# Hybrid trunk: gated FFNs, SSD plus forgetting attention, gated linear recurrence

A Trainium2 kernel in Tile, and a series of changes to it. Each change is traced through the code, then its result is given.

The kernel runs six phases over 256 tokens held as two tiles `xs`: four gated feed-forward phases, one phase that joins a state-space branch with forgetting attention, and one gated linear recurrence. Each phase walks a static plan; `prepare` loads weight slabs by DMA into `raw`, splits each into an F32R `hi` and `lo` pair, and `mm3` or `out_step` sums three products in PSUM. PSUM is four `rot` banks for projections and transposes and four `side` banks for inner matmuls, the hybrid phase's inner transposes and the output accumulators. A pool per phase, `mp`, lies beside the resident pools, and the hybrid phase opens `sd` and later `fx` inside it. Tile derives every semaphore from the tiles that instructions read and write, and a slot is reused once its earlier tile's readers are done.

## The inputs

The reference program's inputs, by name, type and shape:

~~~text
x: float32 [1, 256, 1024]
norm_g: float32 [2, 6, 1024]
ffn_w_in: float32 [2, 2, 1024, 5632]
ffn_w_out: float32 [2, 2, 2816, 1024]
hyb_w_in: float32 [1, 1024, 5656]
ssm_conv_w: float32 [1, 4, 1536]
ssm_conv_b: float32 [1, 1536]
ssm_dt_bias: float32 [1, 16]
ssm_a_log: float32 [1, 16]
ssm_d: float32 [1, 16]
ssm_norm_g: float32 [1, 1024]
fox_b_f: float32 [1, 8]
hyb_w_out: float32 [1, 2048, 1024]
rec_w_in: float32 [1, 1024, 2048]
rec_conv_w: float32 [1, 4, 1024]
rec_conv_b: float32 [1, 1024]
rec_w_a: float32 [1, 8, 128, 128]
rec_b_a: float32 [1, 1024]
rec_w_x: float32 [1, 8, 128, 128]
rec_b_x: float32 [1, 1024]
rec_lambda: float32 [1, 1024]
rec_w_out: float32 [1, 1024, 1024]
~~~

## The kernel

This version passes the check below.

~~~python
from contextlib import ExitStack
import concourse.bass as bass
import concourse.tile as tile
from concourse import mybir
from concourse.masks import make_causal_mask, make_identity, make_upper_triangular
from concourse._compat import with_exitstack
F32 = mybir.dt.float32
F32R = mybir.dt.float32r
AF = mybir.ActivationFunctionType
ALU = mybir.AluOpType
AX = mybir.AxisListType
PSUM = bass.MemoryType.PSUM
P = 128
NT = 2
DM = 1024
KT = DM // P
DFF = 2816
NF = DFF // P
HEADS = 16
FOX = 8
EPS = 1e-6
NEG = -1e30
SLAB = 1024
NA = 3
DEFER_FFN = 7
DEFER_MIX = 5
LOOKAHEAD = 6
def ffn_plan(ph):
    plan = [("A", ph, f, t) for t in range(NT) for f in range(NA)]
    pend, late = list(range(NA)), []
    def out(f):
        plan.append(("O", ph, f, 0))
        if f < NF - DEFER_FFN:
            plan.append(("O", ph, f, 1))
        else:
            late.append(f)
    for f in range(NA, NF):
        plan.append(("B", ph, f))
        for _ in range(2 if len(pend) > 1 else 1):
            out(pend.pop(0))
        pend.append(f)
    while len(pend) > 1:
        out(pend.pop(0))
    for f in late[:2]:
        plan.append(("O", ph, f, 1))
    plan.append(("O", ph, NF - 1, 0))
    plan.append(("END", ph, 0))
    for f in late[2:] + [NF - 1]:
        plan.append(("O", ph, f, 1))
    plan.append(("END", ph, 1))
    return plan
def out_plan(ph, n):
    plan = []
    for k in range(n):
        plan.append(("O", ph, k, 0))
        if k < n - DEFER_MIX:
            plan.append(("O", ph, k, 1))
    plan.append(("END", ph, 0))
    for k in range(n - DEFER_MIX, n):
        plan.append(("O", ph, k, 1))
    plan.append(("END", ph, 1))
    return plan
def hyb_plan(ph):
    plan = []
    for t in range(NT):
        plan += [("V", ph, c, t) for c in range(3)] + [("DTF", ph, t)]
    plan += [("V", ph, 3, t) for t in range(NT)] + [("GATES", ph)]
    plan += [("XBC", ph, c) for c in (8, 9, 10, 11, 0, 1, 2, 3, 4, 5, 6, 7)]
    plan += [("SSD", ph, 0)]
    plan += [("Z", ph, c) for c in range(4)] + [("SSM", ph, 0), ("SSD", ph, 1)]
    plan += [("Z", ph, c) for c in range(4, 8)] + [("SSM", ph, 1)]
    for h in range(FOX):
        plan += [("Q", ph, h), ("K", ph, h), ("FOX", ph, h)]
    return plan + out_plan(ph, 16)
def rec_plan(ph):
    plan = [("RA", ph, c, t) for t in range(NT) for c in range(3)]
    plan += [("RG", ph, n) for n in range(6)]
    plan += [("RX", ph, n) for n in (6, 7)] + [("RG", ph, 6), ("RG", ph, 7)]
    plan += [("GATE", ph, n) for n in range(8)]
    return plan + out_plan(ph, 8)
def slabs_of(op):
    kind, ph = op[0], op[1]
    if kind in ("A", "B", "V", "RA"):
        return [(kind if kind in ("V", "RA") else "I", ph, op[2], j) for j in range(2)]
    if kind in ("XBC", "Z", "Q", "K", "RX", "GATE"):
        return [(kind, ph, op[2])]
    if kind == "O":
        return [("O", ph, op[2])]
    return []
PHASES = (("ffn", 0, 0), ("hyb", 0), ("ffn", 0, 1), ("ffn", 1, 0), ("rec", 0), ("ffn", 1, 1))
@with_exitstack
def hybrid_trunk(ctx: ExitStack, tc: tile.TileContext, x_in, norm_g, ffn_in, ffn_out,
                 hyb_cols, hyb_v, hyb_dtf, conv_s, bias_dtf, a_log, d_rep, ssm_g, hyb_out,
                 rec_a, rec_cols, rec_vec, rec_wa, rec_wx, rec_out, out):
    nc = tc.nc
    pe, act, dve, pool, sp = nc.tensor, nc.scalar, nc.vector, nc.gpsimd, nc.sync
    const = ctx.enter_context(tc.tile_pool(name="const", bufs=1))
    res = ctx.enter_context(tc.tile_pool(name="res", bufs=1))
    rawp = ctx.enter_context(tc.tile_pool(name="rawp", bufs=1))
    wp = ctx.enter_context(tc.tile_pool(name="wp", bufs=1))
    work = ctx.enter_context(tc.tile_pool(name="work", bufs=1))
    psr = ctx.enter_context(tc.tile_pool(name="psr", bufs=4, space=PSUM))
    psa = ctx.enter_context(tc.tile_pool(name="psa", bufs=4, space=PSUM))
    def rot():
        return psr.tile([P, 512], F32, name="rot")
    def side():
        return psa.tile([P, 512], F32, name="side")
    xs = []
    for t in range(NT):
        xt = res.tile([P, DM], F32, name=f"x{t}")
        sp.dma_start(xt, x_in[t * P:(t + 1) * P, :])
        xs.append(xt)
    ident = const.tile([P, P], F32, name="ident")
    make_identity(nc, ident)
    plans = []
    for ph, what in enumerate(PHASES):
        plans.append({"ffn": ffn_plan, "hyb": hyb_plan, "rec": rec_plan}[what[0]](ph))
    order, where = [], {}
    for plan in plans:
        for op in plan:
            for key in slabs_of(op):
                if key not in where:
                    where[key] = len(order)
                    order.append(key)
    def slab_src(key):
        kind, ph = key[0], key[1]
        what = PHASES[ph]
        if kind == "I":
            return ffn_in[what[1], what[2], key[2], key[3]]
        if kind == "O":
            if what[0] == "ffn":
                return ffn_out[what[1], what[2], key[2]]
            return (hyb_out if what[0] == "hyb" else rec_out)[key[2]]
        if kind == "V":
            return hyb_v[key[2], key[3]]
        if kind == "RA":
            return rec_a[key[2], key[3]]
        if kind == "Z":
            return hyb_cols[key[2]]
        if kind == "XBC":
            return hyb_cols[8 + key[2]]
        if kind == "Q":
            return hyb_cols[20 + key[2]]
        if kind == "K":
            return hyb_cols[28 + key[2]]
        if kind == "RX":
            return rec_cols[key[2] - 6]
        return rec_cols[2 + key[2]]
    split, ready = {}, [0]
    pools = {}
    def prepare(n):
        while ready[0] < min(n, len(order)):
            key = order[ready[0]]
            if key[0] == "O" and key[1] not in pools:
                break
            ready[0] += 1
            raw = rawp.tile([P, SLAB], F32, name="raw", bufs=4)
            sp.dma_start(raw, slab_src(key))
            late = key[0] == "O" and PHASES[key[1]][0] == "ffn"
            from_, n_ = (pools[key[1]], 14) if late else (wp, 16)
            hi = from_.tile([P, SLAB], F32R, name="w", bufs=n_)
            lo = from_.tile([P, SLAB], F32R, name="w", bufs=n_)
            act.copy(hi, raw)
            dve.tensor_tensor(lo, raw, hi.bitcast(F32), op=ALU.subtract)
            split[key] = (hi, lo)
    def slabs(op):
        keys = slabs_of(op)
        if keys:
            prepare(max(where[k] for k in keys) + 1 + LOOKAHEAD)
        return [split[k] for k in keys]
    def mm3(ps, pairs):
        n = 3 * len(pairs)
        i = 0
        for lh, ll, rh, rl in pairs:
            for a, b in ((lh, rh), (lh, rl), (ll, rh)):
                pe.matmul(ps, lhsT=a, rhs=b, start=i == 0, stop=i == n - 1)
                i += 1
    def split_to(hi, lo, src):
        act.copy(hi, src)
        dve.tensor_tensor(lo, src, hi.bitcast(F32), op=ALU.subtract)
    powers = const.tile([P, 2], F32, name="powers")
    dve.memset(powers[:, 0:1], -0.5)
    dve.memset(powers[:, 1:2], 0.5)
    def rstd_of(dst, ms, weight):
        pool.tensor_scalar(dst, ms[:, 0:1], ms[:, 1:2], EPS / weight ** 2, op0=ALU.add, op1=ALU.add)
        pool.tensor_tensor(dst, dst, powers[:, 0:1], op=ALU.pow)
    state = {}
    def g_tile(l, j, name):
        g = work.tile([P, DM], F32, name=name, bufs=1)
        sp.dma_start(g, norm_g[l, j:j + 1, :].broadcast_to([P, DM]))
        return g
    def mean_square(src_halves, weight):
        ms = work.tile([P, 2], F32, name="ms", bufs=4)
        for h, src in enumerate(src_halves):
            junk = work.tile([P, 512], F32, name="junk", bufs=1)
            act.activation(junk, src, func=AF.Square, scale=1.0 / (32.0 * weight), accum_out=ms[:, h:h + 1])
        return ms
    def pre_norm(t, xT):
        xt = xs[t]
        ms = mean_square([xt[:, 0:512], xt[:, 512:1024]], 1.0)
        r = work.tile([P, 1], F32, name="r", bufs=4)
        rstd_of(r, ms, 1.0)
        for h in range(2):
            cols = slice(h * 512, (h + 1) * 512)
            xn = work.tile([P, 512], F32, name="xn", bufs=2)
            dve.scalar_tensor_tensor(xn, xt[:, cols], r, state["g_pre"][:, cols], op0=ALU.mult, op1=ALU.mult)
            ps = rot()
            for k in range(4):
                pe.transpose(ps[:, k * P:(k + 1) * P], xn[:, k * P:(k + 1) * P], ident)
            pv = ps.rearrange("p (k c) -> p k c", k=4)
            split_to(xT[0][:, 4 * h:4 * h + 4, t * P:(t + 1) * P], xT[1][:, 4 * h:4 * h + 4, t * P:(t + 1) * P], pv)
    def new_xT():
        return [res.tile([P, KT, NT * P], F32R, name=f"xT{j}") for j in range(2)]
    def finish(t, acc, weight, last):
        xt = xs[t]
        with tc.high_priority():
            ms = mean_square(acc, weight)
            r = work.tile([P, 1], F32, name="r", bufs=4)
            rstd_of(r, ms, weight)
            for h in range(2):
                cols = slice(h * 512, (h + 1) * 512)
                hg = work.tile([P, 512], F32, name="hg", bufs=2)
                dve.tensor_tensor(hg, acc[h], state["g_post"][:, cols], op=ALU.mult)
                dve.scalar_tensor_tensor(xt[:, cols], hg, r, xt[:, cols], op0=ALU.mult, op1=ALU.add)
                if last:
                    sp.dma_start(out[t * P:(t + 1) * P, cols], xt[:, cols])
            if not last:
                if t == 0:
                    state["xT_next"] = new_xT()
                pre_norm(t, state["xT_next"])
    gsrc = [(0, 0), (0, 2), (0, 4), (1, 0), (1, 2), (1, 4)]
    state["g_pre"] = g_tile(0, 0, "g_pre")
    xT = new_xT()
    for t in range(NT):
        pre_norm(t, xT)
    def out_step(acc, k, t, n, act_hl, w_hl):
        cols = slice(t * P, (t + 1) * P)
        for h in range(2):
            wc = slice(h * 512, (h + 1) * 512)
            i = 0
            for a, b in ((0, 0), (0, 1), (1, 0)):
                pe.matmul(acc[h], lhsT=act_hl[a][:, cols], rhs=w_hl[b][:, wc],
                          start=k == 0 and i == 0, stop=k == n - 1 and i == 2)
                i += 1
    def b_tile(ps, xT, w_hl):
        wh, wl = w_hl
        mm3(ps, [(wh[:, k * P:(k + 1) * P], wl[:, k * P:(k + 1) * P], xT[0][:, k, :], xT[1][:, k, :])
                 for k in range(KT)])
    def a_tile(ps, xT, t, s, n=256):
        cols = slice(t * P, (t + 1) * P)
        pairs = []
        for k in range(KT):
            hi, lo = s[k // 4]
            c = slice((k % 4) * n, (k % 4 + 1) * n)
            pairs.append((xT[0][:, k, cols], xT[1][:, k, cols], hi[:, c], lo[:, c]))
        mm3(ps, pairs)
    def run_ffn(ph, plan, xT, weight, hid):
        n_hid = max(DEFER_FFN, NA) + 3
        hidden, accs = {}, {}
        def hidden_tile(f):
            if f not in hidden:
                hidden[f] = [hid.tile([P, NT * P], F32R, name="hid", bufs=2 * n_hid) for _ in range(2)]
            return hidden[f]
        for op in plan:
            kind = op[0]
            s = slabs(op)
            if kind == "A":
                f, t = op[2], op[3]
                ps = rot()
                a_tile(ps[:, 0:256], xT, t, s)
                sg = hid.tile([P, 256], F32, name="sg", bufs=3)
                act.activation(sg[:, 0:P], ps[:, 0:P], func=AF.Silu)
                dve.tensor_tensor(sg[:, P:256], sg[:, 0:P], ps[:, P:256], op=ALU.mult)
                pt = rot()
                pe.transpose(pt[:, 0:P], sg[:, P:256], ident)
                ht = hidden_tile(f)
                cols = slice(t * P, (t + 1) * P)
                split_to(ht[0][:, cols], ht[1][:, cols], pt[:, 0:P])
            elif kind == "B":
                f = op[2]
                pg, pu = rot(), rot()
                for ps, off in ((pg, 0), (pu, P)):
                    pairs = []
                    for k in range(KT):
                        hi, lo = s[k // 4]
                        c = slice((k % 4) * 256 + off, (k % 4) * 256 + off + P)
                        pairs.append((hi[:, c], lo[:, c], xT[0][:, k, :], xT[1][:, k, :]))
                    mm3(ps[:, 0:256], pairs)
                sg = hid.tile([P, 256], F32, name="sg", bufs=3)
                act.activation(sg, pg[:, 0:256], func=AF.Silu)
                h32 = hid.tile([P, 256], F32, name="h32", bufs=2)
                dve.tensor_tensor(h32, sg, pu[:, 0:256], op=ALU.mult)
                ht = hidden_tile(f)
                split_to(ht[0], ht[1], h32)
            elif kind == "O":
                f, t = op[2], op[3]
                if t not in accs:
                    accs[t] = [side(), side()]
                out_step(accs[t], f, t, NF, hidden[f], s[0])
            else:
                finish(op[2], accs[op[2]], weight, ph == len(PHASES) - 1)
    upper = const.tile([P, P], F32, name="upper")
    make_upper_triangular(nc, upper, val=1.0, diag=True)
    ones = const.tile([P, P], F32, name="ones")
    dve.memset(ones, 1.0)
    mask3 = const.tile([P, 3 * P], F32, name="mask3")
    dve.memset(mask3, 0.0)
    make_causal_mask(nc, mask3[:, 0:P], mask_val=NEG)
    make_causal_mask(nc, mask3[:, 2 * P:3 * P], mask_val=NEG)
    def small(src, shape, name):
        t_ = const.tile(shape, F32, name=name)
        act.dma_start(t_, src)
        return t_
    def softplus(dst, u, n, pool_):
        e, z, s = (pool_.tile([P, n], F32, name=f"sp{j}") for j in range(3))
        dve.scalar_tensor_tensor(e, u, -1.0, u, op0=ALU.mult, op1=ALU.max)
        act.activation(e, e, func=AF.Exp, scale=-1.0)
        dve.tensor_scalar(z, e, 2.0, None, op0=ALU.add)
        dve.reciprocal(z, z)
        dve.tensor_tensor(z, z, e, op=ALU.mult)
        dve.tensor_tensor(s, z, z, op=ALU.mult)
        dve.tensor_scalar(e, s, 1.0 / 17.0, None, op0=ALU.mult)
        for c in (15, 13, 11, 9, 7, 5, 3):
            dve.scalar_tensor_tensor(e, e, 1.0 / c, s, op0=ALU.add, op1=ALU.mult)
        dve.scalar_tensor_tensor(e, e, 1.0, z, op0=ALU.add, op1=ALU.mult)
        dve.tensor_scalar(s, u, 0.0, None, op0=ALU.max)
        dve.scalar_tensor_tensor(dst, e, 2.0, s, op0=ALU.mult, op1=ALU.add)
    def conv(ps, wts, dst, pool_):
        act.activation(dst, ps, func=AF.Identity, scale=wts[:, 3:4], bias=wts[:, 4:5])
        for j in (2, 1, 0):
            s = 3 - j
            dve.scalar_tensor_tensor(dst[:, s:256], ps[:, 0:256 - s], wts[:, j:j + 1], dst[:, s:256],
                                     op0=ALU.mult, op1=ALU.add)
    def run_hyb(ph, plan, xT, mp):
        cw = mp.tile([P, 12, 5], F32, name="cw")
        act.dma_start(cw, conv_s)
        dve.tensor_scalar(cw, cw, 0.5, None, op0=ALU.mult)
        dsk = mp.tile([P, 8], F32, name="dsk")
        act.dma_start(dsk, d_rep)
        gs = mp.tile([P, 8], F32, name="gs")
        act.dma_start(gs, ssm_g)
        bias = mp.tile([P, 24], F32, name="bias")
        act.dma_start(bias, bias_dtf.broadcast_to([P, 24]))
        am = mp.tile([P, HEADS], F32, name="am")
        act.dma_start(am, a_log.broadcast_to([P, HEADS]))
        act.activation(am, am, func=AF.Exp)
        wd = mp.tile([P, KT, 24], F32, name="wd")
        act.dma_start(wd, hyb_dtf)
        wdh, wdl = mp.tile([P, KT, 24], F32R, name="wdh"), mp.tile([P, KT, 24], F32R, name="wdl")
        split_to(wdh, wdl, wd)
        v = [mp.tile([P, DM], F32, name=f"v{t}") for t in range(NT)]
        u = mp.tile([P, NT, 24], F32, name="u")
        xc = mp.tile([P, 8, 256], F32, name="xc")
        bc = mp.tile([P, 4, 256], F32, name="bc")
        y = mp.tile([P, 8, 256], F32, name="y")
        dt = mp.tile([P, NT, 24], F32, name="dt")
        d = mp.tile([P, NT, 24], F32, name="d")
        d0f = mp.tile([P, 24], F32, name="d0f")
        cs = mp.tile([P, 64], F32, name="cs")
        dec = mp.tile([P, HEADS], F32, name="dec")
        csT = mp.tile([24, 256], F32, name="csT")
        rows = tc.dram_tile([24, 256], F32, name="rows")
        sd_pool = tc.tile_pool(name="sd", bufs=1)
        sd = sd_pool.__enter__()
        cbm = sd.tile([P, 4, P], F32, name="cbm")
        btok = sd.tile([P, 2, P], F32, name="btok")
        X = [sd.tile([P, DM], F32, name=f"X{t}") for t in range(NT)]
        dX = sd.tile([P, DM], F32, name="dX")
        st = sd.tile([P, DM], F32, name="st")
        heads, accs, qk, fx = {}, {}, {}, []
        def gates():
            fcol = slice(HEADS, HEADS + FOX)
            dve.tensor_scalar(u[:, :, fcol], u[:, :, fcol], -1.0, None, op0=ALU.mult)
            softplus(dt.rearrange("p t c -> p (t c)"), u.rearrange("p t c -> p (t c)"), NT * 24, mp)
            for t in range(NT):
                dve.scalar_tensor_tensor(d[:, t, 0:HEADS], dt[:, t, 0:HEADS], -1.0, am, op0=ALU.mult, op1=ALU.mult)
            dve.tensor_scalar(d[:, :, fcol], dt[:, :, fcol], -1.0, None, op0=ALU.mult)
            dve.memset(d0f[:, 0:HEADS], 0.0)
            dve.tensor_copy(d0f[:, fcol], d[:, 0, fcol])
            ps = side()
            pe.matmul(ps[:, 0:24], lhsT=upper, rhs=d[:, 0, :], start=True, stop=True)
            pe.matmul(ps[:, 24:48], lhsT=upper, rhs=d[:, 1, :], start=True, stop=False)
            pe.matmul(ps[:, 24:48], lhsT=ones, rhs=d0f, start=False, stop=True)
            pe.matmul(ps[:, 48:64], lhsT=ones, rhs=d[:, 0, 0:HEADS], start=True, stop=True)
            dve.tensor_copy(cs, ps[:, 0:64])
            dve.tensor_tensor(dec, cs[:, 48:64], cs[:, 0:HEADS], op=ALU.subtract)
            act.activation(dec, dec, func=AF.Exp)
            pt = side()
            pe.matmul(pt[0:24, 0:P], lhsT=d[:, 0, :], rhs=upper, start=True, stop=True)
            pe.matmul(pt[0:24, P:256], lhsT=d[:, 1, :], rhs=upper, start=True, stop=False)
            pe.matmul(pt[0:24, P:256], lhsT=d0f, rhs=ones, start=False, stop=True)
            dve.tensor_copy(csT, pt[0:24, 0:256])
            act.dma_start(rows, csT)
        def after_conv_bc():
            ps = side()
            for t in range(NT):
                for g in range(2):
                    c = slice(t * P, (t + 1) * P)
                    j = 2 * t + g
                    pe.matmul(ps[:, j * P:(j + 1) * P], lhsT=bc[:, g, c], rhs=bc[:, 2 + g, c], start=True, stop=True)
            dve.tensor_tensor(cbm, ps.rearrange("p (j c) -> p j c", j=4),
                              upper.unsqueeze(1).broadcast_to([P, 4, P]), op=ALU.mult)
            pb = side()
            for g in range(2):
                pe.transpose(pb[:, g * P:(g + 1) * P], bc[:, g, 0:P], ident)
            act.copy(btok, pb[:, 0:256].rearrange("p (g c) -> p g c", g=2))
        def ssd(g):
            hs = slice(8 * g, 8 * g + 8)
            xcols = slice(512 * g, 512 * g + 512)
            for t in range(NT):
                px = side()
                for j in range(4):
                    pe.transpose(px[:, j * P:(j + 1) * P], xc[:, 4 * g + j, t * P:(t + 1) * P], ident)
                dve.tensor_tensor(X[t][:, xcols].rearrange("p (h c) -> p h c", h=8), px.rearrange("p (h c) -> p h c", h=8),
                                  dt[:, t, hs].unsqueeze(2).broadcast_to([P, 8, 64]), op=ALU.mult)
            dve.tensor_tensor(dX[:, xcols].rearrange("p (h c) -> p h c", h=8), X[0][:, xcols].rearrange("p (h c) -> p h c", h=8),
                              dec[:, hs].unsqueeze(2).broadcast_to([P, 8, 64]), op=ALU.mult)
            pst = side()
            pe.matmul(pst, lhsT=btok[:, g, :], rhs=dX[:, xcols], start=True, stop=True)
            act.copy(st[:, xcols], pst)
            for q in range(2):
                h0 = 8 * g + 4 * q
                ca = sd.tile([P, 4, 256], F32, name="ca", bufs=1)
                act.dma_start(ca, rows[h0:h0 + 4, :].rearrange("h t -> (h t)").unsqueeze(0).broadcast_to([P, 4 * 256]))
                gm = []
                for t in range(NT):
                    m = sd.tile([P, 4, P], F32, name="gm", bufs=3)
                    for j in range(4):
                        dve.tensor_scalar(m[:, j, :], ca[:, j, t * P:(t + 1) * P], cs[:, 24 * t + h0 + j:24 * t + h0 + j + 1], 0.0,
                                          op0=ALU.subtract, op1=ALU.min)
                    act.activation(m, m, func=AF.Exp)
                    dve.tensor_tensor(m, m, cbm[:, 2 * t + g, :].unsqueeze(1).broadcast_to([P, 4, P]), op=ALU.mult)
                    gm.append(m)
                ce = sd.tile([P, 4, P], F32, name="ce", bufs=1)
                act.activation(ce, ca[:, :, P:256], func=AF.Exp)
                dve.tensor_tensor(ce, ce, bc[:, 2 + g, P:256].unsqueeze(1).broadcast_to([P, 4, P]), op=ALU.mult)
                for jj in range(2):
                    c = 4 * g + 2 * q + jj
                    py = side()
                    for k in range(2):
                        h, j = h0 + 2 * jj + k, 2 * jj + k
                        r, hc = slice(64 * k, 64 * k + 64), slice(64 * h, 64 * h + 64)
                        pe.matmul(py[r, 0:P], lhsT=X[0][:, hc], rhs=gm[0][:, j, :], start=True, stop=True)
                        pe.matmul(py[r, P:256], lhsT=X[1][:, hc], rhs=gm[1][:, j, :], start=True, stop=False)
                        pe.matmul(py[r, P:256], lhsT=st[:, hc], rhs=ce[:, j, :], start=False, stop=True)
                    dve.scalar_tensor_tensor(y[:, c, :], xc[:, c, :], dsk[:, c:c + 1], py[:, 0:256], op0=ALU.mult, op1=ALU.add)
        def ssm(g):
            tot = mp.tile([P, 256], F32, name="tot", bufs=2)
            for j in range(4):
                c = 4 * g + j
                if j == 0:
                    act.activation(tot, y[:, c, :], func=AF.Square)
                else:
                    sq = mp.tile([P, 256], F32, name="sq", bufs=2)
                    act.activation(sq, y[:, c, :], func=AF.Square)
                    dve.tensor_tensor(tot, tot, sq, op=ALU.add)
            ps = side()
            pe.matmul(ps[:, 0:256], lhsT=ones, rhs=tot, start=True, stop=True)
            rr = mp.tile([P, 256], F32, name="rr", bufs=2)
            dve.tensor_scalar(rr, ps[:, 0:256], 1.0 / 512.0, 4.0 * EPS, op0=ALU.mult, op1=ALU.add)
            pool.tensor_tensor(rr, rr, powers[:, 0:1].broadcast_to([P, 256]), op=ALU.pow)
            for j in range(4):
                c = 4 * g + j
                dve.scalar_tensor_tensor(y[:, c, :], y[:, c, :], gs[:, c:c + 1], rr, op0=ALU.mult, op1=ALU.mult)
        def fox(h):
            qT, kT = qk.pop(("Q", h)), qk.pop(("K", h))
            ps = side()
            pe.matmul(ps[:, 0:P], lhsT=qT[:, 0:P], rhs=kT[:, 0:P], start=True, stop=True)
            pe.matmul(ps[:, P:3 * P], lhsT=qT[:, P:256], rhs=kT, start=True, stop=True)
            cumf = fx[0].tile([P, 256], F32, name="cumf", bufs=3)
            act.dma_start(cumf, rows[HEADS + h:HEADS + h + 1, :].broadcast_to([P, 256]))
            m = fx[0].tile([P, 3 * P], F32, name="m", bufs=2)
            c0, c1 = HEADS + h, 24 + HEADS + h
            dve.scalar_tensor_tensor(m[:, 0:P], mask3[:, 0:P], cs[:, c0:c0 + 1], cumf[:, 0:P], op0=ALU.add, op1=ALU.subtract)
            dve.scalar_tensor_tensor(m[:, P:3 * P], mask3[:, P:3 * P], cs[:, c1:c1 + 1], cumf, op0=ALU.add, op1=ALU.subtract)
            dve.scalar_tensor_tensor(m, ps[:, 0:3 * P], 128.0 ** -0.5, m, op0=ALU.mult, op1=ALU.add)
            mx, sm = mp.tile([P, 2], F32, name="mx", bufs=2), mp.tile([P, 2], F32, name="sm", bufs=2)
            parts = (slice(0, P), slice(P, 3 * P))
            for t, c in enumerate(parts):
                dve.tensor_reduce(mx[:, t:t + 1], m[:, c], axis=AX.X, op=ALU.max, negate=True)
                act.activation(m[:, c], m[:, c], func=AF.Exp, bias=mx[:, t:t + 1], accum_out=sm[:, t:t + 1])
            dve.reciprocal(sm, sm)
            for t, c in enumerate(parts):
                dve.tensor_scalar(m[:, c], m[:, c], sm[:, t:t + 1], None, op0=ALU.mult)
            pt = side()
            for j in range(3):
                pe.transpose(pt[:, j * P:(j + 1) * P], m[:, j * P:(j + 1) * P], ident)
            pT = fx[0].tile([P, 3 * P], F32, name="pT", bufs=2)
            act.copy(pT, pt[:, 0:3 * P])
            hc = slice(h * P, (h + 1) * P)
            po = side()
            pe.matmul(po[:, 0:P], lhsT=v[0][:, hc], rhs=pT[:, 0:P], start=True, stop=True)
            pe.matmul(po[:, P:256], lhsT=v[0][:, hc], rhs=pT[:, P:2 * P], start=True, stop=False)
            pe.matmul(po[:, P:256], lhsT=v[1][:, hc], rhs=pT[:, 2 * P:3 * P], start=False, stop=True)
            heads[8 + h] = [fx[0].tile([P, 256], F32R, name="o", bufs=16) for _ in range(2)]
            split_to(heads[8 + h][0], heads[8 + h][1], po[:, 0:256])
        for op in plan:
            kind = op[0]
            s = slabs(op)
            if kind == "V":
                c, t = op[2], op[3]
                ps = rot()
                a_tile(ps[:, 0:256], xT, t, s)
                act.copy(v[t][:, c * 256:(c + 1) * 256], ps[:, 0:256])
            elif kind == "DTF":
                t = op[2]
                tt = slice(t * P, (t + 1) * P)
                ps = rot()
                mm3(ps[:, 0:24], [(xT[0][:, k, tt], xT[1][:, k, tt], wdh[:, k, :], wdl[:, k, :]) for k in range(KT)])
                dve.tensor_tensor(u[:, t, :], ps[:, 0:24], bias, op=ALU.add)
            elif kind == "GATES":
                gates()
            elif kind == "XBC":
                c = op[2]
                ps = rot()
                b_tile(ps[:, 0:256], xT, s[0])
                h = mp.tile([P, 256], F32, name="hc", bufs=2)
                th = mp.tile([P, 256], F32, name="th", bufs=2)
                conv(ps[:, 0:256], cw[:, c, :], h, mp)
                act.activation(th, h, func=AF.Tanh)
                dve.scalar_tensor_tensor(xc[:, c, :] if c < 8 else bc[:, c - 8, :], th, 1.0, h, op0=ALU.add, op1=ALU.mult)
                if c == 11:
                    after_conv_bc()
            elif kind == "SSD":
                ssd(op[2])
            elif kind == "Z":
                c = op[2]
                ps = rot()
                b_tile(ps[:, 0:256], xT, s[0])
                th = mp.tile([P, 256], F32, name="th", bufs=2)
                act.activation(th, ps[:, 0:256], func=AF.Tanh, scale=0.5)
                sz = mp.tile([P, 256], F32, name="sz", bufs=3)
                dve.scalar_tensor_tensor(sz, th, 1.0, ps[:, 0:256], op0=ALU.add, op1=ALU.mult)
                dve.tensor_tensor(y[:, c, :], y[:, c, :], sz, op=ALU.mult)
            elif kind == "SSM":
                ssm(op[2])
                if op[2] == 1:
                    sd_pool.__exit__(None, None, None)
                    fx_pool = tc.tile_pool(name="fx", bufs=1)
                    fx.append(fx_pool.__enter__())
            elif kind in ("Q", "K"):
                ps = rot()
                b_tile(ps[:, 0:256], xT, s[0])
                qk[(kind, op[2])] = fx[0].tile([P, 256], F32, name="qk", bufs=4)
                act.copy(qk[(kind, op[2])], ps[:, 0:256])
            elif kind == "FOX":
                fox(op[2])
            elif kind == "O":
                k, t = op[2], op[3]
                if k not in heads:
                    heads[k] = [fx[0].tile([P, 256], F32R, name="os", bufs=4) for _ in range(2)]
                    split_to(heads[k][0], heads[k][1], y[:, k, :])
                if t not in accs:
                    accs[t] = [side(), side()]
                out_step(accs[t], k, t, 16, heads[k], s[0])
            else:
                finish(op[2], accs[op[2]], 1.0, False)
        fx_pool.__exit__(None, None, None)
    def run_rec(ph, plan, xT, mp):
        rv = mp.tile([P, 8, 8], F32, name="rv")
        act.dma_start(rv, rec_vec)
        wa, wx = mp.tile([P, 8, P], F32, name="wa"), mp.tile([P, 8, P], F32, name="wx")
        act.dma_start(wa, rec_wa)
        act.dma_start(wx, rec_wx)
        hb = mp.tile([P, 8, 2], F32, name="hb")
        dve.tensor_scalar(hb, rv[:, :, 5:7], 0.5, None, op0=ALU.mult)
        lm, ls = mp.tile([P, 8], F32, name="lm"), mp.tile([P, 8], F32, name="ls")
        dve.tensor_scalar(lm, rv[:, :, 7], -1.0, None, op0=ALU.mult)
        softplus(ls, lm, 8, mp)
        dve.tensor_scalar(ls, ls, -4.0, None, op0=ALU.mult)
        xr = mp.tile([P, 6, 256], F32, name="xr")
        hs = mp.tile([P, 8, 256], F32, name="hs")
        prod, accs = {}, {}
        def lru(n, src):
            c = mp.tile([P, 256], F32, name="c", bufs=3)
            conv(src, rv[:, n, :], c, mp)
            pr, pi = side(), side()
            pe.matmul(pr[:, 0:256], lhsT=wa[:, n, :], rhs=c, start=True, stop=True)
            pe.matmul(pi[:, 0:256], lhsT=wx[:, n, :], rhs=c, start=True, stop=True)
            r = mp.tile([P, 256], F32, name="r", bufs=2)
            i = mp.tile([P, 256], F32, name="i", bufs=2)
            act.activation(r, pr[:, 0:256], func=AF.Tanh, scale=0.5, bias=hb[:, n, 0:1])
            act.activation(i, pi[:, 0:256], func=AF.Tanh, scale=0.5, bias=hb[:, n, 1:2])
            dve.tensor_scalar(r, r, 1.0, ls[:, n:n + 1], op0=ALU.add, op1=ALU.mult)
            a = mp.tile([P, 256], F32, name="a", bufs=2)
            act.activation(a, r, func=AF.Exp)
            act.activation(r, r, func=AF.Tanh, scale=-1.0)
            b = mp.tile([P, 256], F32, name="b", bufs=2)
            dve.tensor_scalar(b, r, 1.0, None, op0=ALU.add)
            dve.reciprocal(b, b)
            dve.scalar_tensor_tensor(b, r, 0.5, b, op0=ALU.mult, op1=ALU.mult)
            pool.tensor_tensor(b, b, powers[:, 1:2].broadcast_to([P, 256]), op=ALU.pow)
            dve.scalar_tensor_tensor(i, i, 1.0, c, op0=ALU.add, op1=ALU.mult)
            dve.tensor_tensor(b, b, i, op=ALU.mult)
            dve.tensor_tensor_scan(hs[:, n, :], a, b, 0.0, op0=ALU.mult, op1=ALU.add)
        for op in plan:
            kind = op[0]
            s = slabs(op)
            if kind == "RA":
                c, t = op[2], op[3]
                ps = rot()
                a_tile(ps[:, 0:256], xT, t, s)
                xa = mp.tile([P, 256], F32, name="xa", bufs=2)
                act.copy(xa, ps[:, 0:256])
                pt = rot()
                for j in range(2):
                    pe.transpose(pt[:, j * P:(j + 1) * P], xa[:, j * P:(j + 1) * P], ident)
                act.copy(xr[:, 2 * c:2 * c + 2, t * P:(t + 1) * P], pt[:, 0:256].rearrange("p (j c) -> p j c", j=2))
            elif kind == "RG":
                if op[2] < 6:
                    lru(op[2], xr[:, op[2], :])
            elif kind == "RX":
                ps = rot()
                b_tile(ps[:, 0:256], xT, s[0])
                lru(op[2], ps[:, 0:256])
            elif kind == "GATE":
                n = op[2]
                ps = rot()
                b_tile(ps[:, 0:256], xT, s[0])
                ge = mp.tile([P, 256], F32, name="ge", bufs=2)
                act.activation(ge, ps[:, 0:256], func=AF.Gelu_apprx_tanh)
                dve.tensor_tensor(ge, ge, hs[:, n, :], op=ALU.mult)
                prod[n] = [mp.tile([P, 256], F32R, name="pr", bufs=16) for _ in range(2)]
                split_to(prod[n][0], prod[n][1], ge)
            elif kind == "O":
                k, t = op[2], op[3]
                if t not in accs:
                    accs[t] = [side(), side()]
                out_step(accs[t], k, t, 8, prod[k], s[0])
            else:
                finish(op[2], accs[op[2]], 1.0, False)
    def run(ph, xT):
        what = PHASES[ph]
        l, j = gsrc[ph]
        state["g_post"] = g_tile(l, j + 1, "g_post")
        if ph + 1 < len(PHASES):
            state["g_pre"] = g_tile(gsrc[ph + 1][0], gsrc[ph + 1][1], "g_pre")
        with tc.tile_pool(name=f"ph{ph}", bufs=1) as mp:
            pools[ph] = mp
            if what[0] == "ffn":
                run_ffn(ph, plans[ph], xT, 0.5, mp)
            elif what[0] == "hyb":
                run_hyb(ph, plans[ph], xT, mp)
            else:
                run_rec(ph, plans[ph], xT, mp)
        return state.get("xT_next")
    for ph in range(len(PHASES)):
        xT = run(ph, xT)
_OUT = (256, 1024)
def _arrays(inp):
    import numpy as np
    a = {k: np.asarray(v) for k, v in inp.items()}
    c = np.ascontiguousarray
    L = a["ffn_w_in"].shape[0]
    w = a["ffn_w_in"].reshape(L, 2, 2, 4, P, 2, NF, P)
    ffn_in = c(w.transpose(0, 1, 6, 2, 4, 3, 5, 7)).reshape(L, 2, NF, 2, P, SLAB)
    ffn_out = a["ffn_w_out"].reshape(L, 2, NF, P, DM)
    hw = a["hyb_w_in"][0]
    def cols(m):
        n = m.shape[1] // P
        return c(m.reshape(KT, P, n, P).transpose(2, 1, 0, 3)).reshape(n, P, SLAB)
    def wide(m):
        n = m.shape[1] // 256
        return c(m.reshape(2, 4, P, n, 256).transpose(3, 0, 2, 1, 4)).reshape(n, 2, P, SLAB)
    z, xbc, dt, q, k, v, f = np.split(hw, np.cumsum([1024, 1536, 16, 1024, 1024, 1024]), axis=1)
    rw = a["rec_w_in"][0]
    chan = lambda m, n: m.reshape(-1, n, P).transpose(2, 1, 0)
    return {
        "x": a["x"].reshape(256, DM),
        "norm_g": a["norm_g"],
        "ffn_in": ffn_in,
        "ffn_out": ffn_out,
        "hyb_cols": np.concatenate([cols(z), cols(xbc), cols(q), cols(k)]),
        "hyb_v": wide(v),
        "hyb_dtf": np.concatenate([dt, f], axis=1).reshape(KT, P, 24).transpose(1, 0, 2),
        "conv_s": np.concatenate([chan(a["ssm_conv_w"][0], 12), chan(a["ssm_conv_b"][0][None], 12)], axis=2),
        "bias_dtf": np.concatenate([a["ssm_dt_bias"], a["fox_b_f"]], axis=1),
        "a_log": a["ssm_a_log"],
        "d_rep": chan(np.repeat(a["ssm_d"][0], 64)[None], 8)[:, :, 0],
        "ssm_g": chan(a["ssm_norm_g"], 8)[:, :, 0],
        "hyb_out": a["hyb_w_out"][0].reshape(16, P, DM),
        "rec_a": wide(rw[:, 1024:1792]),
        "rec_cols": np.concatenate([cols(rw[:, 1792:]), cols(rw[:, :1024])]),
        "rec_vec": np.concatenate([chan(a["rec_conv_w"][0], 8)] + [chan(a[n], 8) for n in
                                  ("rec_conv_b", "rec_b_a", "rec_b_x", "rec_lambda")], axis=2),
        "rec_wa": a["rec_w_a"][0].transpose(1, 0, 2),
        "rec_wx": a["rec_w_x"][0].transpose(1, 0, 2),
        "rec_out": a["rec_w_out"][0].reshape(8, P, DM),
    }
def kernel(**inputs):
    import numpy as np
    import concourse.bacc as bacc
    from concourse.bass_utils import run_bass_kernel_spmd
    nc = bacc.Bacc("TRN2", target_bir_lowering=False, num_devices=1)
    arrays, args = {}, []
    for name, a in _arrays(inputs).items():
        a = np.ascontiguousarray(a)
        arrays[f"in_{name}_dram"] = a
        args.append(nc.dram_tensor(f"in_{name}_dram", a.shape, mybir.dt.from_np(a.dtype), kind="ExternalInput").ap())
    args.append(nc.dram_tensor("out_0_dram", _OUT, F32, kind="ExternalOutput").ap())
    with tile.TileContext(nc) as tc:
        hybrid_trunk(tc, *args)
    r = run_bass_kernel_spmd(nc, [arrays], core_ids=[0])
    return r.results[0]["out_0_dram"].reshape(1, 256, 1024)
~~~

## The check

Each version is built for the chip and then run in the instruction-level simulator with its race detector on. The run must end, and the outputs must be finite and agree with the reference within bounds. A version can fail by a data race (a PSUM bank conflict among them), a semaphore race, a deadlock, NaN or inf, wrong values, a read of memory that it has not written, or a refusal by the build. The simulator fills memory that was never written with NaN and refuses most reads of bytes that still belong to an earlier tile. Tile gives a tile its slot at its first write; tiles of one tag take their slots in the order in which the code first writes them, while other ready work may be reordered; a deadlock over slots is found when the kernel is built.

## Change 1, to the kernel above

~~~diff
--- before.py
+++ after.py
@@ -455,13 +455,19 @@
                     act.activation(sq, y[:, c, :], func=AF.Square)
                     dve.tensor_tensor(tot, tot, sq, op=ALU.add)
             ps = side()
-            pe.matmul(ps[:, 0:256], lhsT=ones, rhs=tot, start=True, stop=True)
-            rr = mp.tile([P, 256], F32, name="rr", bufs=2)
-            dve.tensor_scalar(rr, ps[:, 0:256], 1.0 / 512.0, 4.0 * EPS, op0=ALU.mult, op1=ALU.add)
-            pool.tensor_tensor(rr, rr, powers[:, 0:1].broadcast_to([P, 256]), op=ALU.pow)
+            for t in range(NT):
+                pe.matmul(ps[:, t:t + 1], lhsT=tot[:, t * P:(t + 1) * P], rhs=ones[:, 0:1], start=True, stop=True)
+            rr = mp.tile([P, NT], F32, name="rr", bufs=2)
+            dve.tensor_scalar(rr, ps[:, 0:NT], 1.0 / 512.0, 4.0 * EPS, op0=ALU.mult, op1=ALU.add)
+            pool.tensor_tensor(rr, rr, powers[:, 0:1].broadcast_to([P, NT]), op=ALU.pow)
+            pr = side()
+            for t in range(NT):
+                dg = mp.tile([P, P], F32, name="dg", bufs=2)
+                dve.tensor_scalar(dg, ident, rr[:, t:t + 1], None, op0=ALU.mult)
+                pe.matmul(pr[:, t * P:(t + 1) * P], lhsT=ones, rhs=dg, start=True, stop=True)
             for j in range(4):
                 c = 4 * g + j
-                dve.scalar_tensor_tensor(y[:, c, :], y[:, c, :], gs[:, c:c + 1], rr, op0=ALU.mult, op1=ALU.mult)
+                dve.scalar_tensor_tensor(y[:, c, :], y[:, c, :], gs[:, c:c + 1], pr[:, 0:256], op0=ALU.mult, op1=ALU.mult)
         def fox(h):
             qT, kT = qk.pop(("Q", h)), qk.pop(("K", h))
             ps = side()
~~~

The change makes `ssm` compute the reciprocal root on a `[P, NT]` tile with tokens on partitions, then spread it over all partitions through a scaled `ident` and a matmul with `ones` into `pr`. Two things are to be checked: whether `pr` holds each token's factor at its own column on every partition, and whether the `start=True` matmuls sharing a bank in `ps` and `pr` leave each other's columns intact.

`tot` has channels on partitions and tokens on columns. Taking `tot[:, t * P:(t + 1) * P]` as `lhsT` against `ones[:, 0:1]` puts the channel sum of token 128t + p at partition p, column t of `ps`. `rr` keeps that layout through the power, so `dg` is a diagonal with `rr[p, t]` at (p, p). With `ones` as `lhsT`, every output partition sums column c of `dg`, whose one nonzero entry is `rr[c, t]`. Column 128t + c of `pr` therefore holds that token's factor on all 128 partitions.

`ps` and `pr` each take one `side` bank, and two matmuls write disjoint columns of it. The Trainium skill, "PSUM — Partial Sum Buffer", states that the first-matmul flag clears written bits over the bank and leaves the data. Each matmul here is a whole group with `start=True, stop=True`; nothing accumulates later, so the cleared bits cost nothing.

The final `dve.scalar_tensor_tensor` has one PSUM tensor input, `pr`. The two `dg` slots serve the two values of `t`, and the next call waits for their matmuls.

Verdict: it passes the check.

Result: the version passed the check.

## Change 2, to the kernel above

~~~diff
--- before.py
+++ after.py
@@ -485,14 +485,14 @@
             pt = side()
             for j in range(3):
                 pe.transpose(pt[:, j * P:(j + 1) * P], m[:, j * P:(j + 1) * P], ident)
-            pT = fx[0].tile([P, 3 * P], F32, name="pT", bufs=2)
+            pT = mp.tile([P, 3 * P], F32, name="pT", bufs=2)
             act.copy(pT, pt[:, 0:3 * P])
             hc = slice(h * P, (h + 1) * P)
             po = side()
             pe.matmul(po[:, 0:P], lhsT=v[0][:, hc], rhs=pT[:, 0:P], start=True, stop=True)
             pe.matmul(po[:, P:256], lhsT=v[0][:, hc], rhs=pT[:, P:2 * P], start=True, stop=False)
             pe.matmul(po[:, P:256], lhsT=v[1][:, hc], rhs=pT[:, 2 * P:3 * P], start=False, stop=True)
-            heads[8 + h] = [fx[0].tile([P, 256], F32R, name="o", bufs=16) for _ in range(2)]
+            heads[8 + h] = [mp.tile([P, 256], F32R, name="o", bufs=24) for _ in range(2)]
             split_to(heads[8 + h][0], heads[8 + h][1], po[:, 0:256])
         for op in plan:
             kind = op[0]
~~~

The change allocates `pT` and the `o` tiles in `mp` instead of `fx[0]`, and raises `o` from 16 to 24 buffers. Two things are to be checked: whether `mp`, with these tiles added, fits in SBUF beside `sd` and later `fx` and the resident pools, and whether every `heads[8 + h]` pair keeps its slots until the last `out_step` that reads it.

`mp` is opened by the `with` in `run` and lasts the whole phase; `sd` is entered inside it. Before the diff `mp` holds 46.375 KiB per partition: `v`, `xc` and `y` 8 each, `bc` 4, the rest 18.375. `pT` adds 2 × 1.5 = 3 KiB and `o` 24 × 1 = 24, giving 73.375.

The Trainium skill, "SBUF — State Buffer", leaves 208 KiB per partition on trn2 after the descriptor scratch. `const`, `res`, `rawp`, `wp` and `work` take 3.03 + 24 + 16 + 64 + 18.25 = 125.28. Less than 9.4 KiB remains, while `sd` needs `X` 8, `gm` 6, `dX`, `st` and `ca` 4 each, `cbm` and `ce` 2 each and `btok` 1: 31 KiB. `sd` cannot be placed.

The `o` slots themselves hold: eight heads take 16 tiles of 24, so none is reused. What stays in `fx`, 14 KiB of `qk`, `cumf`, `m` and `os`, would not fit beside 73.375 either, but `fx` is entered only after `sd` exits, so `sd` is met first.

Verdict: the build refuses it.

Result: the version was refused by the build.

~~~text
ValueError: Not enough space for pool "sd" with 31 kb per partition, max_allocated=0 in MemoryType.SB. There was 9.1875 kb per partition left
  Pool allocated at kernel.py:364
  line 702, in kernel: hybrid_trunk(tc, *args)
~~~

## Change 3, to the kernel above

~~~diff
--- before.py
+++ after.py
@@ -420,11 +420,11 @@
             act.copy(st[:, xcols], pst)
             for q in range(2):
                 h0 = 8 * g + 4 * q
-                ca = sd.tile([P, 4, 256], F32, name="ca", bufs=1)
+                ca = mp.tile([P, 4, 256], F32, name="ca", bufs=2)
                 act.dma_start(ca, rows[h0:h0 + 4, :].rearrange("h t -> (h t)").unsqueeze(0).broadcast_to([P, 4 * 256]))
                 gm = []
                 for t in range(NT):
-                    m = sd.tile([P, 4, P], F32, name="gm", bufs=3)
+                    m = mp.tile([P, 4, P], F32, name="gm", bufs=4)
                     for j in range(4):
                         dve.tensor_scalar(m[:, j, :], ca[:, j, t * P:(t + 1) * P], cs[:, 24 * t + h0 + j:24 * t + h0 + j + 1], 0.0,
                                           op0=ALU.subtract, op1=ALU.min)
~~~

The change allocates `ca` and `gm` in `mp` instead of `sd`, with two and four buffers instead of one and three. Two things are to be checked: whether each `ca` and `gm` slot is rewritten only after the last read of its earlier tile, and whether `mp`, holding these buffers for the whole phase, fits in SBUF beside both `sd` and the later `fx`.

Each pass over `q` writes one `ca` and two `gm` tiles and reads them only within that pass: `ca` by the `dve.tensor_scalar` lines and the exponential into `ce`, `gm` by the `py` matmuls. The third pass takes the slots of the first, and Tile holds its writes until those readers have finished. Both rotations are ordered.

`mp` held 46.375 KiB per partition and gains 2 × 4 = 8 for `ca` and 4 × 2 = 8 for `gm`: 62.375. The Trainium skill, "SBUF — State Buffer", gives 224 − 16 = 208 KiB usable. `const`, `res`, `rawp`, `wp` and `work` hold 125.28, so less than 20.4 KiB is free when `sd_pool.__enter__()` runs.

`sd` has lost 4 + 6 KiB but still needs `X` 8, `dX` 4, `st` 4, `cbm` 2, `ce` 2 and `btok` 1: 21 KiB. It falls short by over half a KiB and the pool cannot be placed. `fx`, at 33 KiB, would overflow too, but it is opened only after `sd` is closed.

Verdict: the build refuses it.

Result: the version was refused by the build.

~~~text
ValueError: Not enough space for pool "sd" with 21 kb per partition, max_allocated=0 in MemoryType.SB. There was 20.1875 kb per partition left
  Pool allocated at kernel.py:364
  line 702, in kernel: hybrid_trunk(tc, *args)
~~~
